# A change to a kernel

A Trainium2 kernel in raw Bass. Each change is traced through the code before it is run; then its result is given, and at the end why.

## The inputs

From the reference program:

~~~python
D_MODEL = 1024
BATCH = 1
SEQ = 1024
DEPTH = 1
MIX_WIDTH = D_MODEL
ATT_WIDTH = MIX_WIDTH // 2
SSD_WIDTH = MIX_WIDTH - ATT_WIDTH
DA_HEADS = 4
DA_HEAD_DIM = ATT_WIDTH // (2 * DA_HEADS)
DA_V_DIM = 2 * DA_HEAD_DIM
ROPE_THETA = 10000.0
Q_BLOCK = 128
SSD_HEAD_DIM = 64
SSD_HEADS = SSD_WIDTH // SSD_HEAD_DIM
SSD_GROUPS = 2
SSD_STATE = 128
SSD_CONV = 4
SSD_CHUNK = 128
PEER_HEADS = 8
PEER_NKEYS = 128
PEER_EXPERTS = PEER_NKEYS * PEER_NKEYS
PEER_TOPK = 16
PEER_DKEY = 256
PEER_TOKEN_BLOCK = 128
LN_EPS = 1e-5
RMS_EPS = 1e-5
QK_COLS = DA_HEADS * 2 * DA_HEAD_DIM
V_COLS = DA_HEADS * DA_V_DIM
SSD_BC = SSD_GROUPS * SSD_STATE
CONV_CH = SSD_WIDTH + 2 * SSD_BC
SPLIT_SIZES = [QK_COLS, QK_COLS, V_COLS, SSD_WIDTH, CONV_CH, SSD_HEADS]
IN_COLS = sum(SPLIT_SIZES)
kernel_name = 'hymba_diffattn_ssd_peer_deepnorm'
~~~

The reference program's inputs, by name, type and shape:

~~~text
x: float32 [1, 1024, 1024]
positions: int32 [1, 1024]
w_in: float32 [1, 1024, 3080]
w_out: float32 [1, 1024, 1024]
lambda_q1: float32 [1, 64]
lambda_k1: float32 [1, 64]
lambda_q2: float32 [1, 64]
lambda_k2: float32 [1, 64]
subln_g: float32 [1, 128]
conv_w: float32 [1, 4, 1024]
conv_b: float32 [1, 1024]
dt_bias: float32 [1, 8]
a_log: float32 [1, 8]
d_skip: float32 [1, 8]
ssd_norm_g: float32 [1, 512]
ln1_g: float32 [1, 1024]
ln1_b: float32 [1, 1024]
peer_wq: float32 [1, 1024, 2048]
peer_keys: float32 [1, 8, 2, 128, 128]
peer_u: float32 [1, 16384, 1024]
peer_v: float32 [1, 16384, 1024]
ln2_g: float32 [1, 1024]
ln2_b: float32 [1, 1024]
~~~

## The kernel

This version passes the check below. Parts that the changes do not touch are left out, as marked.

~~~python
import math
from contextlib import ExitStack
import numpy as np
import concourse.bass as bass
from concourse import mybir
F32 = mybir.dt.float32
U32 = mybir.dt.uint32
I32 = mybir.dt.int32
ALU = mybir.AluOpType
ACT = mybir.ActivationFunctionType
AX = mybir.AxisListType
P = 128
ATT = SSD = 512
DA_HEADS = 4
DA_DIM = 64
DA_V = 128
HALF = DA_DIM // 2
SSD_HEADS = 8
SSD_DIM = 64
CONV = 4
# ... lines 21 to 28 left out
D = 1024
T = 1024
NT = T // P
KC = D // P
HEADS = 8
NKEYS = 128
DKEY = 256
TOPK = 16
SLOTS = HEADS * TOPK
RING = 8
DIAGS = 8
LAG = 2
# ... lines 41 to 48 stand in the diff
            return (to or ctx).enter_context(nc.sbuf_tensor(name, shape, dt))
        def sem(name):
            return ctx.enter_context(nc.semaphore(name))
        bank = [ctx.enter_context(nc.psum_tensor(f"bank{i}", [P, 512], F32)) for i in range(4)]
        wide = [ctx.enter_context(nc.psum_tensor(f"wide{i}", [P, 1024], F32)) for i in range(2)]
        bank += [w[:, i * 512:(i + 1) * 512] for w in wide for i in range(2)]
# ... lines 55 to 66 stand in the diff
        minus_lam = sb("minus_lam", [P, 1])
        const_ready = sem("const_ready")
        w_out_in = sem("w_out_in")
# ... lines 70 to 75 stand in the diff
        cw = sb("cw", [P, KC, CONV], to=scan)
        cb = sb("cb", [P, KC], to=scan)
# ... lines 78 to 80 left out
        lam_exp = sb("lam_exp", [P, 2], to=scan)
        pos_i = sb("pos_i", [P, NT], I32, to=scan)
# ... lines 83 to 89 stand in the diff
        per_head = [P, NT, SSD_HEADS]
        xs = sb("xs", [P, SSD], to=scan)
# ... lines 92 to 120 left out
        trig_ready = sem("trig_ready")
# ... lines 122 to 153 left out
        XT, BC, L, YO, ST, YD = bank[2], bank[3], bank[4], bank[5], bank[6], bank[7]
        flat = "p c h -> p (c h)"
# ... lines 156 to 164 left out
        with nc.Block() as block:
# ... lines 166 to 211 left out
            def _(pe):
# ... lines 213 to 259 left out
                for n, (kind, _) in enumerate(blocks):
# ... lines 261 to 287 left out
                    if n == 1:
                        pe.wait_ge(dt_in, 16).then_inc(dt_in, -16)
                        for t in range(NT):
                            for c in range(KC):
                                last = mm.matmul(BC[:, t * SSD_HEADS:(t + 1) * SSD_HEADS], xt[:, c, t * P:(t + 1) * P],
# ... lines 293 to 297 left out
            def _(act):
# ... lines 299 to 301 left out
                act.dma_start(cw[:], conv_w).then_inc(small_in, 16)
                act.dma_start(cb[:], conv_b).then_inc(small_in, 16)
                act.dma_start(w_dt[:], w_in[:, 3072:3072 + SSD_HEADS].rearrange("(c p) n -> p c n", p=P)).then_inc(dt_in, 16)
                for dst, src in ((bias_dt, dt_bias), (log_a, a_log), (skip, d_skip), (norm_g, ssd_norm_g)):
                    act.dma_start(dst[:], src.partition_broadcast(P)).then_inc(vecs_in, 16)
                for free in (*bank_free, xt_free, l_free):
                    act.sem_inc(free, 1)
# ... lines 309 to 315 stand in the diff
                    act.wait_ge(conv_ready, 1).then_inc(conv_ready, -1)
                    act_.activation(xbc[:, ch, CONV - 1:], conv[:], ACT.Silu, bias=cb[:, ch:ch + 1])
                    act.drain().then_inc(conv_free, 1)
                def evacuate(dst, func, group):
                    act.wait_ge(act_group, 1).then_inc(act_group, -1)
                    act_.activation(dst, bank[group % 2][:], func).then_inc(bank_free[group % 2], 1)
                for ch in range(KC):
                    for half in range(2):
                        at = CONV - 1 + half * 512
# ... lines 325 to 381 left out
            def _(dve):
# ... lines 383 to 392 left out
                full = [P, NT, HALF]
# ... lines 394 to 400 stand in the diff
                    dve.drain()
# ... lines 402 to 539 left out
        probs = sb("probs", [P, 3, 2, T])
        wt = sb("wt", [P, 2, NT, P])
        xtile = sb("xtile", [P, D])
        res = sb("res", [P, D])
        x1 = sb("x1", [P, D])
        x1t = sb("x1t_out", [P, KC, P])
        g1 = sb("g1", [P, D])
        b1 = sb("b1", [P, D])
# ... lines 548 to 553 stand in the diff
        av = sb("av", [P, DA_HEADS])
        ar = sb("ar", [P, DA_HEADS])
        stats = sb("stats1", [P, 2, 6])
# ... lines 557 to 562 stand in the diff
        mx_ready = [sem(f"mx_ready{i}") for i in range(2)]
        probs_ready = sem("probs_ready")
        w_ready = sem("w_ready")
        t_done = [sem(f"t_done{i}") for i in range(2)]
        t_free = [sem(f"t_free{i}") for i in range(2)]
# ... lines 568 to 576 left out
        op_free = sem("op_free")
# ... lines 578 to 585 left out
        x1t_ready = sem("x1t_ready")
# ... lines 587 to 593 stand in the diff
        with nc.Block() as block:
            @block.sync
# ... lines 596 to 602 stand in the diff
                    sp.dma_start(x1_dram[t * P:(t + 1) * P, :], x1[:]).then_inc(x1_landed, 16)
                    sp.wait_ge(x1t_ready, 1).then_inc(x1t_ready, -1)
                    sp.dma_start(x1t_dram[t * P:(t + 1) * P, :], x1t[:].rearrange("p c n -> p (c n)")).then_inc(x1t_landed, 16)
                sp.wait_ge(x1_landed, 16).then_inc(x1_landed, -16)
# ... lines 607 to 612 stand in the diff
                        pool.tensor_tensor(ar[:], av[:], half_neg[:], ALU.pow).then_inc(ar_ready, 1)
                    if tail(n, 10) is not None:
# ... lines 615 to 617 left out
            def _(pe):
                pe.wait_ge(w_out_in, 32)
                def scores(n):
                    t, h = divmod(n, DA_HEADS)
                    keys = (t + 1) * P
                    for c in range(2):
                        rows = slice(c * DA_DIM, (c + 1) * DA_DIM)
                        pe.wait_ge(sc_free[c], 1).then_inc(sc_free[c], -1)
                        for k0 in range(0, keys, 512):
                            k1 = min(keys, k0 + 512)
                            diagonal = k1 == keys
                            last = mm.matmul(SC[c][:, k0:k1], q_t[rows, h, t * P:(t + 1) * P], k_t[rows, h, k0:k1],
                                             start=True, stop=not diagonal)
                            if diagonal:
                                last = mm.matmul(SC[c][:, k1 - P:k1], ident[:], mask_qk[:], start=False, stop=True)
                        last.then_inc(sc_done[c], 1)
# ... lines 634 to 644 stand in the diff
                        pe.wait_ge(pv_free, 1).then_inc(pv_free, -1)
                    pe.wait_ge(wt_ready, 1).then_inc(wt_ready, -1)
                    for k in range(t + 1):
                        last = mm.matmul(PV[:, h * P:(h + 1) * P], wt[:, n % 2, k, :], val[:, k, h * P:(h + 1) * P],
                                         start=(k == 0), stop=(k == t))
                    if h == DA_HEADS - 1:
                        last.then_inc(pv_done, 1)
# ... lines 652 to 689 stand in the diff
                        for c in range(2):
# ... lines 691 to 693 left out
                            act.drain().then_inc(sc_free[c], 1)
                        act.sem_inc(probs_ready, 1)
# ... lines 696 to 706 stand in the diff
                        act_.activation(att[:], PV[:], ACT.Copy)
# ... lines 708 to 733 stand in the diff
                for n in range(last_step + 1):
                    if n < items:
                        keys = (n // DA_HEADS + 1) * P
                        for c in range(2):
                            dve.wait_ge(sc_done[c], 1).then_inc(sc_done[c], -1)
# ... lines 739 to 742 left out
                    if 1 <= n < items + 1:
                        m = n - 1
                        keys = (m // DA_HEADS + 1) * P
# ... lines 746 to 784 left out
                    if tail(n, 11) is not None:
# ... lines 786 to 790 left out
                        vec.tensor_tensor(x1[:], x1[:], g1[:], ALU.mult)
                        dve.drain()
# ... lines 793 to 798 stand in the diff
    dve.drain()
# ... lines 800 to 803 left out
    vec.tensor_scalar(tmp, tmp, -0.5, 1.5, ALU.mult, ALU.add)
# ... lines 805 to 811 stand in the diff
        def ps(name, shape):
            return ctx.enter_context(nc.psum_tensor(name, shape, F32))
        def sem(name):
            return ctx.enter_context(nc.semaphore(name))
        wq = sb("wq", [P, KC, HEADS * DKEY])
        keys = sb("keys", [P, HEADS * 2 * NKEYS])
# ... lines 818 to 822 left out
        b2 = sb("b2", [P, D])
# ... lines 824 to 830 stand in the diff
        coef_v = sb("coef_v", [P, 2, TOPK])
        dots = sb("dots", [P, 2, TOPK])
        gelu = sb("gelu", [P, 2, TOPK])
        rsum = sb("rsum", [P, 1])
        zero = sb("zero2", [P, 512])
# ... lines 836 to 858 stand in the diff
        var = sb("var2", [P, 1])
# ... lines 860 to 862 left out
        q_ps = ps("q_ps", [P, 512])
        qt_ps = ps("qt_ps", [P, 512])
        sc_ps = ps("sc_ps", [P, 512])
        weights_in = sem("weights_in2")
# ... lines 867 to 877 left out
        ids_ready = sem("ids_ready")
        q_done = sem("q_done")
        q_copied = sem("q_copied")
        qt_done = sem("qt_done")
        qt_copied = sem("qt_copied")
        sc_done = sem("sc_done")
        sc_free = sem("sc_free")
        top_ready = sem("top_ready")
        top_free = sem("top_free")
# ... lines 887 to 898 left out
        consts = sem("consts2")
# ... lines 900 to 906 stand in the diff
            body(NT, False, True, True)
            body(NT + 1, False, False, True)
        def groups(eng, more, ended, sums, group, turn):
# ... lines 910 to 912 left out
            if more:
                with eng.Fori(1, HEADS // 2) as half:
                    for par in range(2):
                        group(half * 2 + par, par, sums)
# ... lines 917 to 925 stand in the diff
                    sp.dma_start(x1t_sel[:].rearrange("p c n -> p (c n)"),
                                 x1t_dram[bass.ds(r * P, P), :]).then_inc(sel_in, 16)
                if u:
                    sp.wait_ge(xu_free, 1).then_inc(xu_free, -1)
                    sp.dma_start(x1_u[:], x1_dram[bass.ds((r - 1) * P, P), :]).then_inc(xu_in, 16)
# ... lines 931 to 940 stand in the diff
            round_(NT + 1, False, False, True)
# ... lines 942 to 948 stand in the diff
            for m, diagonal in ((ident, 1.0), (alpha_ident, ALPHA)):
                pool.affine_select(out=m[:], in_=m[:], compare_op=ALU.not_equal, fill=diagonal, base=0,
                                   pattern=[[-1, P]], channel_multiplier=1).then_inc(consts, 1)
# ... lines 952 to 955 left out
            def round_(r, sel, u, ended):
                def group(g, par, v):
                    if u:
                        pool.wait_ge(ids_ready, 1).then_inc(ids_ready, -1)
                        pool.tensor_copy(ids_u[:, par, :], ids_all[:, bass.ds(((r - 1) * HEADS + g) * TOPK, TOPK)])\
                            .then_inc(pool_step, 1)
                        pool.wait_ge(pool_step, 1).then_inc(pool_step, -1)
                    if v:
                        pool.tensor_copy(ids_v[:, par, :], ids_all[:, bass.ds(((r - 1) * HEADS + g - LAG) * TOPK, TOPK)])\
                            .then_inc(pool_step, 1)
                        pool.wait_ge(pool_step, 1).then_inc(pool_step, -1)
                    for j in range(TOPK):
                        slot = j % RING
                        if u:
                            pool.wait_ge(u_free, 1).then_inc(u_free, -1)
                            gather(u_ring, slot, peer_u, ids_u, par, j, u_landed)
                        if v:
                            pool.wait_ge(v_free, 1).then_inc(v_free, -1)
                            gather(v_ring, slot, peer_v, ids_v, par, j, v_landed)
                if u or ended:
                    groups(pool, u, ended, u, group, lambda: None)
            rounds(pool, round_)
        @block.tensor
        def _(pe):
# ... lines 980 to 989 stand in the diff
                            last = nc.tensor.matmul(acc[c][:], zero[:, 0:P], zero[:], start=False, stop=True, skip_group_check=True)
                        last.then_inc(acc_done, 1)
                    if u:
                        pe.wait_ge(xu_for_pe, 1).then_inc(xu_for_pe, -1)
                        pe.wait_ge(acc_free, 1).then_inc(acc_free, -1)
                        for c in range(2):
                            last = nc.tensor.matmul(acc[c][:], alpha_ident[:], x1_u[:, c * 512:(c + 1) * 512],
                                                    start=True, stop=False, skip_group_check=True)
                        last.then_inc(opened, 1)
                def group(g, par, v):
# ... lines 1000 to 1012 left out
                    if sel:
                        for c in range(KC):
                            last = nc.tensor.matmul(q_ps[:, 0:DKEY], x1t_sel[:, c, :], wq[:, c, bass.ds(g * DKEY, DKEY)],
                                                    start=(c == 0), stop=(c == KC - 1))
                        last.then_inc(q_done, 1)
                    if v:
                        add_rows(4, 8)
# ... lines 1020 to 1026 stand in the diff
                    if sel:
# ... lines 1028 to 1034 stand in the diff
                        add_rows(12, 16)
                groups(pe, sel or u, ended, u, group, turn)
            rounds(pe, round_)
        @block.scalar
        def _(act):
            act.sem_inc(sel_free, 1)
            act.sem_inc(top_free, 1)
            act.wait_ge(consts, 3)
            def round_(r, sel, u, ended):
                def turn():
                    if ended:
                        act.wait_ge(var_ready, 1).then_inc(var_ready, -1)
                        nc.scalar.activation(std[:], var[:], ACT.Sqrt).then_inc(std_ready, 1)
                def group(g, par, v):
                    def diagonals(j0, j1):
                        for j in range(j0, j1):
                            act.wait_ge(diag_free, 1).then_inc(diag_free, -1)
                            nc.scalar.activation(diag[:, j % DIAGS, :], ident[:], ACT.Copy,
                                                 scale=coef_v[:, par, j:j + 1]).then_inc(diag_ready, 1)
                    if v:
                        act.wait_ge(coef_ready, 1).then_inc(coef_ready, -1)
                        nc.scalar.activation(coef_v[:, par, :], coef_all[:, bass.ds(((r - 1) * HEADS + g - LAG) * TOPK, TOPK)], ACT.Copy)
                        act.drain()
# ... lines 1058 to 1075 stand in the diff
                groups(act, sel or u, ended, u, group, turn)
                if sel:
                    act.sem_inc(sel_free, 1)
            rounds(act, round_)
        @block.vector
        def _(dve):
            vec = nc.vector
            dve.sem_inc(u_free, RING)
            dve.sem_inc(sc_free, 1)
            dve.sem_inc(xu_free, 1)
            dve.sem_inc(acc_free, 1)
            dve.sem_inc(diag_free, DIAGS - 1)
# ... lines 1088 to 1143 stand in the diff
                    dve.sem_inc(xu_for_pe, 1)
                if isinstance(r, int) and r == NT:
                    dve.wait_ge(top_free, 1).then_inc(top_free, -1)
                def group(g, par, v):
# ... lines 1148 to 1154 stand in the diff
                                                     ALU.mult, ALU.add, dots[:, par, j:j + 1]).then_inc(u_free, 1)
                    if u:
                        dve.drain().then_inc(dots_ready, 1)
                        at = bass.ds(((r - 1) * HEADS + g) * TOPK, TOPK)
# ... lines 1159 to 1187 left out
                if u:
                    dve.wait_ge(opened, 1).then_inc(opened, -1)
                    dve.sem_inc(xu_free, 1)
            rounds(dve, round_)
_INS = ['x', 'x_t', 'positions', 'w_in', 'w_out', 'lambda_q1', 'lambda_k1', 'lambda_q2', 'lambda_k2', 'subln_g', 'conv_w',
        'conv_b', 'dt_bias', 'a_log', 'd_skip', 'ssd_norm_g', 'ln1_g', 'ln1_b', 'peer_wq', 'peer_keys', 'peer_u', 'peer_v',
        'ln2_g', 'ln2_b']
def build(nc, x, x_t, positions, w_in, w_out, lambda_q1, lambda_k1, lambda_q2, lambda_k2, subln_g, conv_w, conv_b, dt_bias,
# ... lines 1196 to 1204 stand in the diff
    a = {name: np.asarray(v)[0] for name, v in inputs.items()}
# ... lines 1206 to 1219 left out
~~~

## The check

Each version is built for the chip and then run in the instruction-level simulator with its race detector on. The run must end, and the outputs must be finite and agree with the reference within bounds. A version can fail by a data race, a semaphore race, a deadlock, NaN or inf, wrong values, a read of memory that it has not written, or a refusal by the build. The simulator fills memory that was never written with NaN and refuses most reads of bytes that still belong to an earlier tile. The race detector takes semaphore waits and drains, with what follows from them, as order. Queue order serves between TensorE's matmuls and transposes, except in the row-tile case below; on another engine it does not order a compute instruction's write after an earlier compute instruction's read, whatever the distance. It also counts as data races, when nothing orders them, two engines on one PSUM bank and 32-partition quadrant, reads included; two matmuls from different row tiles of one tiling mode into one bank and quadrant; and two Pool instructions in which different Q7 cores both read or both write the same 16 partitions, the cores being counted from each operand's start partition. A wait on an engine's compute instruction covers its earlier compute instructions. Most reads of SBUF or PSUM bytes last written under another tensor's name are refused, padding included.

## Change 1, to the kernel above

~~~diff
--- before.py
+++ after.py
@@ -41,8 +41,76 @@
 ALPHA = 2.0 ** 0.25
 LN_EPS = 1e-5
 NEG = -3.0e38
+class Choice:
+    def __init__(self, sb, tag):
+        def buf(name, shape, dt=F32):
+            return sb(name + tag, shape, dt)
+        self.q_sb = buf("q_sb", [P, DKEY])
+        self.qt_sb = buf("qt_sb", [P, 2, P])
+        self.val = buf("val", [P, 2, TOPK])
+        self.idx = buf("idx", [P, 2, TOPK], U32)
+        self.idx_f = buf("idx_f", [P, 2, TOPK])
+        self.work = buf("work", [P, 2, NKEYS])
+        self.cand = buf("cand", [P, TOPK, TOPK])
+        self.cand2 = buf("cand2", [P, TOPK * TOPK])
+        self.top = buf("top", [P, TOPK])
+        self.neg_max = buf("neg_max", [P, 1])
+        self.pos = buf("pos", [P, TOPK], U32)
+        self.ab = buf("ab", [P, 2, TOPK], U32)
+        self.ab_f = buf("ab_f", [P, 2, TOPK])
+        self.onehot = buf("onehot", [P, 2, TOPK, TOPK])
+        self.picked = buf("picked", [P, 2, TOPK])
+        self.iota16 = buf("iota16", [P, TOPK])
+        self.iota_i = buf("iota_i", [P, TOPK], I32)
+def choose_experts(vec, dve, b, scores, ids, sc_done, sc_free, top_free, top_ready):
+    dve.wait_ge(sc_done, 1).then_inc(sc_done, -1)
+    for c in range(2):
+        s = scores[:, c * NKEYS:(c + 1) * NKEYS]
+        vec.max(b.val[:, c, 0:8], s)
+    dve.drain()
+    for c in range(2):
+        s = scores[:, c * NKEYS:(c + 1) * NKEYS]
+        vec.max_index(b.idx[:, c, 0:8], b.val[:, c, 0:8], s)
+        vec.match_replace(b.work[:, c, :], b.val[:, c, 0:8], s, NEG)
+    dve.drain().then_inc(sc_free, 1)
+    for c in range(2):
+        vec.max(b.val[:, c, 8:16], b.work[:, c, :])
+    dve.drain()
+    for c in range(2):
+        vec.max_index(b.idx[:, c, 8:16], b.val[:, c, 8:16], b.work[:, c, :])
+    vec.tensor_tensor(b.cand[:], b.val[:, 0, :].unsqueeze(2).broadcast_to([P, TOPK, TOPK]),
+                      b.val[:, 1, :].unsqueeze(1).broadcast_to([P, TOPK, TOPK]), ALU.add)
+    dve.drain()
+    vec.tensor_copy(b.idx_f[:], b.idx[:])
+    dve.wait_ge(top_free, 1).then_inc(top_free, -1)
+    flat = b.cand[:].rearrange("p a b -> p (a b)")
+    vec.max(b.top[:, 0:8], flat)
+    dve.drain()
+    vec.max_index(b.pos[:, 0:8], b.top[:, 0:8], flat)
+    vec.match_replace(b.cand2[:], b.top[:, 0:8], flat, NEG)
+    dve.drain()
+    vec.max(b.top[:, 8:16], b.cand2[:])
+    vec.tensor_scalar(b.neg_max[:], b.top[:, 0:1], -1.0, None, ALU.mult)
+    dve.drain().then_inc(top_ready, 1)
+    vec.max_index(b.pos[:, 8:16], b.top[:, 8:16], b.cand2[:])
+    dve.drain()
+    vec.tensor_scalar(b.ab[:, 0, :], b.pos[:], 4, None, ALU.logical_shift_right)
+    vec.tensor_scalar(b.ab[:, 1, :], b.pos[:], TOPK - 1, None, ALU.bitwise_and)
+    dve.drain()
+    vec.tensor_copy(b.ab_f[:], b.ab[:])
+    dve.drain()
+    full = [P, 2, TOPK, TOPK]
+    vec.tensor_tensor(b.onehot[:], b.ab_f[:].unsqueeze(3).broadcast_to(full),
+                      b.iota16[:].unsqueeze(1).unsqueeze(1).broadcast_to(full), ALU.is_equal)
+    dve.drain()
+    vec.tensor_tensor(b.onehot[:], b.onehot[:], b.idx_f[:].unsqueeze(2).broadcast_to(full), ALU.mult)
+    dve.drain()
+    vec.tensor_reduce(b.picked[:], b.onehot[:], AX.X, ALU.add)
+    dve.drain()
+    return vec.scalar_tensor_tensor(out=ids, in0=b.picked[:, 0, :],
+                             scalar=float(NKEYS), in1=b.picked[:, 1, :], op0=ALU.mult, op1=ALU.add)
 def build_mixer(nc, x, x_t, positions, w_in, w_out, lambdas, subln_g, conv_w, conv_b, dt_bias, a_log,
-                d_skip, ssd_norm_g, ln1_g, ln1_b, x1_dram, x1t_dram):
+                d_skip, ssd_norm_g, ln1_g, ln1_b, x1_dram, x1t_dram, peer_wq, keys_t, ids_first, exp_first):
     vec, act_, mm = nc.vector, nc.scalar, nc.tensor
     with ExitStack() as ctx:
         def sb(name, shape, dt=F32, to=None):
@@ -55,12 +123,10 @@
         ident = sb("ident", [P, P])
         upper = sb("upper", [P, P])
         ones = sb("ones", [P, P])
-        mask_sl = sb("mask_sl", [P, 4, P])
         mask_qk = sb("mask_qk", [P, P])
         q_t = sb("q_t", [P, DA_HEADS, T])
         k_t = sb("k_t", [P, DA_HEADS, T])
         val = sb("val1", [P, NT, ATT])
-        xt = sb("xt", [P, KC, T])
         w_ring = sb("w_ring", [P, 2, KC, 512])
         half_neg = sb("half_neg", [P, 4])
         lam = sb("lam", [P, 1])
@@ -70,6 +136,8 @@
         z = sb("z", [P, NT, SSD])
         step = sem("pool_step1")
         scan = ExitStack()
+        mask_sl = sb("mask_sl", [P, 4, P], to=scan)
+        xt = sb("xt", [P, KC, T], to=scan)
         xbc = sb("xbc", [P, KC, CONV - 1 + T], to=scan)
         dt_raw = sb("dt_raw", [P, NT * SSD_HEADS], to=scan)
         w_dt = sb("w_dt", [P, KC, SSD_HEADS], to=scan)
@@ -83,7 +151,7 @@
         pos_f = sb("pos_f", [P, NT], to=scan)
         freq = sb("freq", [P, HALF], to=scan)
         ang = sb("ang", [P, NT, HALF], to=scan)
-        turns = sb("turns", [P, 2, NT, HALF], to=scan)
+        whole = sb("whole", [P, NT, HALF], to=scan)
         trig = sb("trig", [P, 2, NT, HALF], to=scan)
         roped = sb("roped", [P, 2, ATT], to=scan)
         prod = sb("prod", [P, 2, ATT // 2], to=scan)
@@ -309,7 +377,7 @@
                 act.wait_ge(small_in, 16 * 7)
                 act.wait_ge(vecs_in, 64)
                 act.wait_ge(turns_ready, 1).then_inc(turns_ready, -1)
-                act_.activation(trig[:], turns[:], ACT.Sin).then_inc(trig_ready, 1)
+                act_.activation(trig[:], trig[:], ACT.Sin).then_inc(trig_ready, 1)
                 act.wait_ge(lam_ready, 1).then_inc(lam_ready, -1)
                 act_.activation(lam_exp[:], lam_dot[:], ACT.Exp).then_inc(lam_exped, 1)
                 def smooth(ch):
@@ -394,7 +462,7 @@
                 vec.tensor_tensor(ang[:], pos_f[:].unsqueeze(2).broadcast_to(full), freq[:].unsqueeze(1).broadcast_to(full), ALU.mult)
                 dve.drain()
                 for i, quarter in enumerate((0.25, 0.0)):
-                    t, n = turns[:, i], trig[:, i]
+                    t, n = trig[:, i], whole[:]
                     vec.tensor_scalar(n, ang[:], 1 / TURN, quarter, ALU.mult, ALU.add)
                     dve.drain()
                     vec.tensor_scalar(n, n, ROUND, None, ALU.add)
@@ -548,6 +616,7 @@
         att = sb("att", [P, ATT])
         att_sq = sb("att_sq", [P, ATT])
         sub_g = sb("sub_g", [P, DA_V])
+        mix_t = sb("mix_t", [P, KC, P])
         mx = sb("mx", [P, 2, 2])
         rsum = sb("rsum1", [P, 3, 2])
         rinv = sb("rinv", [P, 2])
@@ -557,6 +626,21 @@
         mv = sb("mv1", [P, 2])
         var = sb("var1", [P, 1])
         rstd = sb("rstd1", [P, 1])
+        b = Choice(sb, "_first")
+        x1t_first = sb("x1t_first", [P, KC, P])
+        wq_head = sb("wq_head", [P, 2, KC, DKEY])
+        keys_head = sb("keys_head", [P, 2, DKEY])
+        wq_in = [sem(f"wq_in{i}") for i in range(2)]
+        wq_free = sem("wq_free")
+        x1t_first_ready = sem("x1t_first_ready")
+        q_done = sem("q_done1")
+        q_copied = sem("q_copied1")
+        qt_done = sem("qt_done1")
+        qt_copied = sem("qt_copied1")
+        head_scored = sem("head_scored")
+        top_free = sem("top_free1")
+        top_ready = sem("top_ready1")
+        iota_ready = sem("iota_ready")
         norm_in = sem("norm_in")
         sc_done = [sem(f"sc_done{i}") for i in range(2)]
         sc_free = [sem(f"sc_free{i}1") for i in range(2)]
@@ -587,7 +671,11 @@
         x1t_landed = sem("x1t_landed")
         SC, TP, PV, OP = wide, bank[0:2], bank[2], bank[3]
         items = NT * DA_HEADS
-        last_step = items - 1 + 12
+        CHOICE = 15
+        last_step = CHOICE + DA_HEADS * (HEADS - 1) + 3
+        def choice(n, lag):
+            g, rest = divmod(n - CHOICE - lag, DA_HEADS)
+            return g if rest == 0 and 0 <= g < HEADS else None
         def tail(n, lag):
             t, rest = divmod(n - lag, DA_HEADS)
             return t if rest == 0 and 0 <= t < NT else None
@@ -596,7 +684,16 @@
             def _(sp):
                 for dst, src in ((g1, ln1_g), (b1, ln1_b), (sub_g, subln_g)):
                     sp.dma_start(dst[:], src.partition_broadcast(P)).then_inc(norm_in, 16)
+                def load_head(g):
+                    sp.dma_start(wq_head[:, g % 2, :, :],
+                                 peer_wq[:, g * DKEY:(g + 1) * DKEY].rearrange("(c p) n -> p c n", p=P)).then_inc(wq_in[g % 2], 16)
+                    sp.dma_start(keys_head[:, g % 2, :], keys_t[:, g * DKEY:(g + 1) * DKEY]).then_inc(wq_in[g % 2], 16)
+                for g in range(2):
+                    load_head(g)
                 for t in range(NT):
+                    if t >= 2:
+                        sp.wait_ge(wq_free, 1).then_inc(wq_free, -1)
+                        load_head(t)
                     sp.wait_ge(xtile_free, 1).then_inc(xtile_free, -1)
                     sp.dma_start(xtile[:], x[t * P:(t + 1) * P, :]).then_inc(xtile_in, 16)
                     sp.wait_ge(x1_ready, 1).then_inc(x1_ready, -1)
@@ -607,6 +704,7 @@
                 sp.wait_ge(x1t_landed, 16).then_inc(x1t_landed, -16)
             @block.gpsimd
             def _(pool):
+                pool.iota(b.iota_i[:], [[1, TOPK]], base=0, channel_multiplier=0).then_inc(iota_ready, 1)
                 for n in range(last_step + 1):
                     if tail(n, 7) is not None:
                         pool.wait_ge(av_ready, 1).then_inc(av_ready, -1)
@@ -634,11 +732,11 @@
                 def turn(n):
                     t = n // DA_HEADS
                     pe.wait_ge(w_ready, 1).then_inc(w_ready, -1)
-                    for b in range(t // 4 + 1):
-                        pe.wait_ge(t_free[b], 1).then_inc(t_free[b], -1)
-                        for k in range(4 * b, min(4 * b + 4, t + 1)):
-                            last = mm.transpose(TP[b][:, (k % 4) * P:(k % 4 + 1) * P], probs[:, n % 3, 0, k * P:(k + 1) * P], ident[:])
-                        last.then_inc(t_done[b], 1)
+                    for h2 in range(t // 4 + 1):
+                        pe.wait_ge(t_free[h2], 1).then_inc(t_free[h2], -1)
+                        for k in range(4 * h2, min(4 * h2 + 4, t + 1)):
+                            last = mm.transpose(TP[h2][:, (k % 4) * P:(k % 4 + 1) * P], probs[:, n % 3, 0, k * P:(k + 1) * P], ident[:])
+                        last.then_inc(t_done[h2], 1)
                 def weigh(n):
                     t, h = divmod(n, DA_HEADS)
                     if h == 0:
@@ -652,38 +750,60 @@
                 for n in range(last_step + 1):
                     if n < items:
                         scores(n)
+                    if (g := choice(n, 0)) is not None:
+                        if g == 0:
+                            pe.wait_ge(x1t_first_ready, 1)
+                        pe.wait_ge(wq_in[g % 2], 32).then_inc(wq_in[g % 2], -32)
+                        pe.wait_ge(op_free, 1).then_inc(op_free, -1)
+                        for c in range(KC):
+                            last = mm.matmul(OP[:, 0:DKEY], x1t_first[:, c, :], wq_head[:, g % 2, c, :],
+                                             start=(c == 0), stop=(c == KC - 1))
+                        last.then_inc(q_done, 1)
+                    if choice(n, 1) is not None:
+                        pe.wait_ge(q_copied, 1).then_inc(q_copied, -1)
+                        for c in range(2):
+                            last = mm.transpose(OP[:, DKEY + c * P:DKEY + (c + 1) * P], b.q_sb[:, c * P:(c + 1) * P], ident[:])
+                        last.then_inc(qt_done, 1)
+                    if (g := choice(n, 2)) is not None:
+                        pe.wait_ge(qt_copied, 1).then_inc(qt_copied, -1)
+                        for c in range(2):
+                            last = mm.matmul(OP[:, c * NKEYS:(c + 1) * NKEYS], b.qt_sb[:, c, :],
+                                             keys_head[:, g % 2, c * NKEYS:(c + 1) * NKEYS], start=True, stop=True)
+                        last.then_inc(head_scored, 1)
+                        pe.sem_inc(wq_free, 1)
                     if 2 <= n < items + 2:
                         turn(n - 2)
                     if 3 <= n < items + 3:
                         weigh(n - 3)
                     if tail(n, 9) is not None:
                         pe.wait_ge(att_ready, 1).then_inc(att_ready, -1)
-                        for b, src in ((0, att[:]), (1, z[:, tail(n, 9), :])):
-                            pe.wait_ge(t_free[b], 1).then_inc(t_free[b], -1)
+                        for h2, src in ((0, att[:]), (1, z[:, tail(n, 9), :])):
+                            pe.wait_ge(t_free[h2], 1).then_inc(t_free[h2], -1)
                             for i in range(4):
-                                last = mm.transpose(TP[b][:, i * P:(i + 1) * P], src[:, i * P:(i + 1) * P], ident[:])
-                            last.then_inc(t_done[b], 1)
+                                last = mm.transpose(TP[h2][:, i * P:(i + 1) * P], src[:, i * P:(i + 1) * P], ident[:])
+                            last.then_inc(t_done[h2], 1)
                     if (t := tail(n, 10)) is not None:
                         pe.wait_ge(mix_ready, 1).then_inc(mix_ready, -1)
                         for half in range(2):
                             pe.wait_ge(op_free, 1).then_inc(op_free, -1)
                             for c in range(KC):
-                                last = mm.matmul(OP[:], xt[:, c, t * P:(t + 1) * P], w_ring[:, half, c, :],
+                                last = mm.matmul(OP[:], mix_t[:, c, :], w_ring[:, half, c, :],
                                                  start=(c == 0), stop=(c == KC - 1))
                             last.then_inc(op_done, 1)
                     if tail(n, 12) is not None:
                         pe.wait_ge(x1_turn, 1).then_inc(x1_turn, -1)
-                        for b in range(2):
-                            pe.wait_ge(t_free[b], 1).then_inc(t_free[b], -1)
+                        for h2 in range(2):
+                            pe.wait_ge(t_free[h2], 1).then_inc(t_free[h2], -1)
                             for i in range(4):
-                                at = (4 * b + i) * P
-                                last = mm.transpose(TP[b][:, i * P:(i + 1) * P], x1[:, at:at + P], ident[:])
-                            last.then_inc(t_done[b], 1)
+                                at = (4 * h2 + i) * P
+                                last = mm.transpose(TP[h2][:, i * P:(i + 1) * P], x1[:, at:at + P], ident[:])
+                            last.then_inc(t_done[h2], 1)
             @block.scalar
             def _(act):
                 for s in (*t_free, *sc_free, pv_free):
                     act.sem_inc(s, 1)
                 act.sem_inc(x1t_landed, 16)
+                act.sem_inc(top_free, 1)
                 for n in range(last_step + 1):
                     if n < items:
                         keys = (n // DA_HEADS + 1) * P
@@ -696,11 +816,11 @@
                     if 2 <= n < items + 2:
                         m = n - 2
                         t = m // DA_HEADS
-                        for b in range(t // 4 + 1):
-                            k0, k1 = 4 * b, min(4 * b + 4, t + 1)
-                            act.wait_ge(t_done[b], 1).then_inc(t_done[b], -1)
-                            act_.activation(wt[:, m % 2, k0:k1, :].rearrange("p k n -> p (k n)"), TP[b][:, 0:(k1 - k0) * P], ACT.Copy)
-                            act.drain().then_inc(t_free[b], 1)
+                        for h2 in range(t // 4 + 1):
+                            k0, k1 = 4 * h2, min(4 * h2 + 4, t + 1)
+                            act.wait_ge(t_done[h2], 1).then_inc(t_done[h2], -1)
+                            act_.activation(wt[:, m % 2, k0:k1, :].rearrange("p k n -> p (k n)"), TP[h2][:, 0:(k1 - k0) * P], ACT.Copy)
+                            act.drain().then_inc(t_free[h2], 1)
                         act.sem_inc(wt_ready, 1)
                     if tail(n, 6) is not None:
                         act.wait_ge(pv_done, 1).then_inc(pv_done, -1)
@@ -708,26 +828,41 @@
                         act.drain().then_inc(pv_free, 1)
                         act.sem_inc(att_copied, 1)
                     if (t := tail(n, 9)) is not None:
-                        for b in range(2):
-                            act.wait_ge(t_done[b], 1).then_inc(t_done[b], -1)
-                            act_.activation(xt[:, 4 * b:4 * b + 4, t * P:(t + 1) * P], TP[b][:].rearrange("p (i n) -> p i n", i=4),
-                                            ACT.Copy)
-                            act.drain().then_inc(t_free[b], 1)
+                        for h2 in range(2):
+                            act.wait_ge(t_done[h2], 1).then_inc(t_done[h2], -1)
+                            act_.activation(mix_t[:, 4 * h2:4 * h2 + 4, :].rearrange("p i n -> p (i n)"), TP[h2][:], ACT.Copy)
+                            act.drain().then_inc(t_free[h2], 1)
                         act.sem_inc(mix_ready, 1)
                     if tail(n, 12) is not None:
                         act.wait_ge(x1t_landed, 16).then_inc(x1t_landed, -16)
-                        for b in range(2):
-                            act.wait_ge(t_done[b], 1).then_inc(t_done[b], -1)
-                            act_.activation(x1t[:, 4 * b:4 * b + 4, :].rearrange("p i n -> p (i n)"), TP[b][:], ACT.Copy)
-                            act.drain().then_inc(t_free[b], 1)
+                        for h2 in range(2):
+                            act.wait_ge(t_done[h2], 1).then_inc(t_done[h2], -1)
+                            act_.activation(x1t[:, 4 * h2:4 * h2 + 4, :].rearrange("p i n -> p (i n)"), TP[h2][:], ACT.Copy)
+                            if n == 12:
+                                act_.activation(x1t_first[:, 4 * h2:4 * h2 + 4, :].rearrange("p i n -> p (i n)"), TP[h2][:], ACT.Copy)
+                            act.drain().then_inc(t_free[h2], 1)
+                        if n == 12:
+                            act.sem_inc(x1t_first_ready, 1)
                         act.sem_inc(x1t_ready, 1)
                         act.sem_inc(x1_free, 1)
+                    if choice(n, 0) is not None:
+                        act.wait_ge(q_done, 1).then_inc(q_done, -1)
+                        act_.activation(b.q_sb[:], OP[:, 0:DKEY], ACT.Copy).then_inc(q_copied, 1)
+                    if choice(n, 1) is not None:
+                        act.wait_ge(qt_done, 1).then_inc(qt_done, -1)
+                        act_.activation(b.qt_sb[:].rearrange("p c n -> p (c n)"), OP[:, DKEY:DKEY + 2 * P], ACT.Copy).then_inc(qt_copied, 1)
+                    if (g := choice(n, 3)) is not None:
+                        act.wait_ge(top_ready, 1).then_inc(top_ready, -1)
+                        act_.activation(exp_first[:, g * TOPK:(g + 1) * TOPK], b.top[:], ACT.Exp,
+                                        bias=b.neg_max[:, 0:1]).then_inc(top_free, 1)
             @block.vector
             def _(dve):
                 dve.sem_inc(op_free, 1)
                 dve.sem_inc(xtile_free, 1)
                 dve.sem_inc(x1_free, 1)
                 dve.sem_inc(x1_landed, 16)
+                dve.wait_ge(iota_ready, 1)
+                vec.tensor_copy(b.iota16[:], b.iota_i[:])
                 dve.wait_ge(norm_in, 48)
                 vec.tensor_scalar(sub_g[:], sub_g[:], 1.0 - LAMBDA_INIT, None, ALU.mult)
                 dve.drain()
@@ -793,6 +928,8 @@
                         vec.tensor_tensor(x1[:], x1[:], b1[:], ALU.add)
                         dve.drain().then_inc(x1_ready, 1)
                         dve.sem_inc(x1_turn, 1)
+                    if (g := choice(n, 2)) is not None:
+                        choose_experts(vec, dve, b, OP, ids_first[:, g * TOPK:(g + 1) * TOPK], head_scored, op_free, top_free, top_ready)
 def refine_rsqrt(nc, dve, out, var, std, tmp):
     vec = nc.vector
     vec.reciprocal(out, std)
@@ -805,7 +942,7 @@
     dve.drain()
     vec.tensor_tensor(out, out, tmp, ALU.mult)
     dve.drain()
-def build_experts(nc, x1_dram, x1t_dram, peer_wq, keys_t, peer_u, peer_v, ln2_g, ln2_b, out):
+def build_experts(nc, x1_dram, x1t_dram, ids_first, exp_first, peer_wq, keys_t, peer_u, peer_v, ln2_g, ln2_b, out):
     with ExitStack() as ctx:
         def sb(name, shape, dt=F32):
             return ctx.enter_context(nc.sbuf_tensor(name, shape, dt))
@@ -824,7 +961,6 @@
         y = sb("y", [P, D])
         ids_all = sb("ids_all", [P, NT * SLOTS], U32)
         exp_all = sb("exp_all", [P, NT * SLOTS])
-        sum_all = sb("sum_all", [P, NT * HEADS])
         coef_all = sb("coef_all", [P, NT * SLOTS])
         ids_u = sb("ids_u", [P, 2, TOPK], U32)
         ids_v = sb("ids_v", [P, 2, TOPK], U32)
@@ -836,23 +972,7 @@
         diag = sb("diag", [P, DIAGS, P])
         ident = sb("ident2", [P, P])
         alpha_ident = sb("alpha_ident", [P, P])
-        q_sb = sb("q_sb", [P, DKEY])
-        qt_sb = sb("qt_sb", [P, 2, P])
-        val = sb("val", [P, 2, TOPK])
-        idx = sb("idx", [P, 2, TOPK], U32)
-        idx_f = sb("idx_f", [P, 2, TOPK])
-        work = sb("work", [P, 2, NKEYS])
-        cand = sb("cand", [P, TOPK, TOPK])
-        cand2 = sb("cand2", [P, TOPK * TOPK])
-        top = sb("top", [P, TOPK])
-        neg_max = sb("neg_max", [P, 1])
-        pos = sb("pos", [P, TOPK], U32)
-        ab = sb("ab", [P, 2, TOPK], U32)
-        ab_f = sb("ab_f", [P, 2, TOPK])
-        onehot = sb("onehot", [P, 2, TOPK, TOPK])
-        picked = sb("picked", [P, 2, TOPK])
-        iota16 = sb("iota16", [P, TOPK])
-        iota_i = sb("iota_i", [P, TOPK], I32)
+        b = Choice(sb, "_later")
         stats = sb("stats", [P, 2, 6])
         mv = sb("mv", [P, 2])
         rstd = sb("rstd", [P, 1])
@@ -900,7 +1020,6 @@
         zero_ready = sem("zero_ready")
         pool_step = sem("pool_step")
         def rounds(eng, body):
-            body(0, True, False, False)
             body(1, True, True, False)
             with eng.Fori(2, NT) as r:
                 body(r, True, True, True)
@@ -917,9 +1036,6 @@
         block = ctx.enter_context(nc.Block())
         @block.sync
         def _(sp):
-            sp.dma_start(keys[:], keys_t).then_inc(weights_in, 16)
-            for c in range(KC):
-                sp.dma_start(wq[:, c, :], peer_wq[c * P:(c + 1) * P, :]).then_inc(weights_in, 16)
             def round_(r, sel, u, ended):
                 if sel:
                     sp.wait_ge(sel_free, 1).then_inc(sel_free, -1)
@@ -931,10 +1047,12 @@
                 if ended:
                     sp.wait_ge(y_ready, 1).then_inc(y_ready, -1)
                     sp.dma_start(out[bass.ds((r - 2) * P, P), :], y[:]).then_inc(y_free, 16)
-            round_(0, True, False, False)
+            round_(1, True, True, False)
+            sp.dma_start(keys[:], keys_t).then_inc(weights_in, 16)
+            for c in range(KC):
+                sp.dma_start(wq[:, c, :], peer_wq[c * P:(c + 1) * P, :]).then_inc(weights_in, 16)
             sp.dma_start(g2[:], ln2_g.partition_broadcast(P)).then_inc(ln2_in, 16)
             sp.dma_start(b2[:], ln2_b.partition_broadcast(P)).then_inc(ln2_in, 16)
-            round_(1, True, True, False)
             with sp.Fori(2, NT) as r:
                 round_(r, True, True, True)
             round_(NT, False, True, True)
@@ -942,7 +1060,7 @@
             sp.wait_ge(y_free, 16)
         @block.gpsimd
         def _(pool):
-            pool.iota(iota_i[:], [[1, TOPK]], base=0, channel_multiplier=0).then_inc(consts, 1)
+            pool.iota(b.iota_i[:], [[1, TOPK]], base=0, channel_multiplier=0).then_inc(consts, 1)
             pool.memset(ident[:], 0.0).then_inc(pool_step, 1)
             pool.memset(alpha_ident[:], 0.0).then_inc(pool_step, 1)
             pool.wait_ge(pool_step, 2).then_inc(pool_step, -2)
@@ -980,10 +1098,11 @@
             pe.sem_inc(v_free, RING)
             pe.wait_ge(consts, 3)
             pe.wait_ge(zero_ready, 1)
-            pe.wait_ge(weights_in, 16 * (KC + 1))
             def round_(r, sel, u, ended):
                 if sel:
                     pe.wait_ge(sel_in, 16).then_inc(sel_in, -16)
+                if isinstance(r, int) and sel:
+                    pe.wait_ge(weights_in, 16 * (KC + 1))
                 def turn():
                     if ended:
                         for c in range(2):
@@ -1020,7 +1139,7 @@
                     if sel:
                         pe.wait_ge(q_copied, 1).then_inc(q_copied, -1)
                         for c in range(2):
-                            last = nc.tensor.transpose(qt_ps[:, c * P:(c + 1) * P], q_sb[:, c * P:(c + 1) * P], ident[:])
+                            last = nc.tensor.transpose(qt_ps[:, c * P:(c + 1) * P], b.q_sb[:, c * P:(c + 1) * P], ident[:])
                         last.then_inc(qt_done, 1)
                     if v:
                         add_rows(8, 12)
@@ -1028,7 +1147,7 @@
                         pe.wait_ge(qt_copied, 1).then_inc(qt_copied, -1)
                         pe.wait_ge(sc_free, 1).then_inc(sc_free, -1)
                         for c in range(2):
-                            last = nc.tensor.matmul(sc_ps[:, c * NKEYS:(c + 1) * NKEYS], qt_sb[:, c, :],
+                            last = nc.tensor.matmul(sc_ps[:, c * NKEYS:(c + 1) * NKEYS], b.qt_sb[:, c, :],
                                                     keys[:, bass.ds(g * 2 * NKEYS + c * NKEYS, NKEYS)], start=True, stop=True)
                         last.then_inc(sc_done, 1)
                     if v:
@@ -1058,18 +1177,18 @@
                         diagonals(0, 8)
                     if sel:
                         act.wait_ge(q_done, 1).then_inc(q_done, -1)
-                        nc.scalar.activation(q_sb[:], q_ps[:, 0:DKEY], ACT.Copy).then_inc(q_copied, 1)
+                        nc.scalar.activation(b.q_sb[:], q_ps[:, 0:DKEY], ACT.Copy).then_inc(q_copied, 1)
                     if v:
                         diagonals(8, 12)
                     if sel:
                         act.wait_ge(qt_done, 1).then_inc(qt_done, -1)
-                        nc.scalar.activation(qt_sb[:].rearrange("p c n -> p (c n)"), qt_ps[:, 0:2 * P], ACT.Copy).then_inc(qt_copied, 1)
+                        nc.scalar.activation(b.qt_sb[:].rearrange("p c n -> p (c n)"), qt_ps[:, 0:2 * P], ACT.Copy).then_inc(qt_copied, 1)
                     if v:
                         diagonals(12, 16)
                     if sel:
                         act.wait_ge(top_ready, 1).then_inc(top_ready, -1)
-                        nc.scalar.activation(exp_all[:, bass.ds((r * HEADS + g) * TOPK, TOPK)], top[:], ACT.Exp,
-                                             bias=neg_max[:, 0:1]).then_inc(top_free, 1)
+                        nc.scalar.activation(exp_all[:, bass.ds((r * HEADS + g) * TOPK, TOPK)], b.top[:], ACT.Exp,
+                                             bias=b.neg_max[:, 0:1]).then_inc(top_free, 1)
                     if u:
                         act.wait_ge(dots_ready, 1).then_inc(dots_ready, -1)
                         nc.scalar.activation(gelu[:, par, :], dots[:, par, :], ACT.Gelu).then_inc(gelu_ready, 1)
@@ -1088,56 +1207,11 @@
             dve.sem_inc(y_free, 16)
             vec.memset(zero[:], 0.0).then_inc(zero_ready, 1)
             dve.wait_ge(consts, 3)
-            vec.tensor_copy(iota16[:], iota_i[:])
+            vec.tensor_copy(b.iota16[:], b.iota_i[:])
+            vec.tensor_copy(ids_all[:, 0:SLOTS], ids_first[:])
+            vec.tensor_copy(exp_all[:, 0:SLOTS], exp_first[:])
             dve.drain()
-            def choose(r, g):
-                dve.wait_ge(sc_done, 1).then_inc(sc_done, -1)
-                for c in range(2):
-                    s = sc_ps[:, c * NKEYS:(c + 1) * NKEYS]
-                    vec.max(val[:, c, 0:8], s)
-                dve.drain()
-                for c in range(2):
-                    s = sc_ps[:, c * NKEYS:(c + 1) * NKEYS]
-                    vec.max_index(idx[:, c, 0:8], val[:, c, 0:8], s)
-                    vec.match_replace(work[:, c, :], val[:, c, 0:8], s, NEG)
-                dve.drain().then_inc(sc_free, 1)
-                for c in range(2):
-                    vec.max(val[:, c, 8:16], work[:, c, :])
-                dve.drain()
-                for c in range(2):
-                    vec.max_index(idx[:, c, 8:16], val[:, c, 8:16], work[:, c, :])
-                vec.tensor_tensor(cand[:], val[:, 0, :].unsqueeze(2).broadcast_to([P, TOPK, TOPK]),
-                                  val[:, 1, :].unsqueeze(1).broadcast_to([P, TOPK, TOPK]), ALU.add)
-                dve.drain()
-                vec.tensor_copy(idx_f[:], idx[:])
-                dve.wait_ge(top_free, 1).then_inc(top_free, -1)
-                flat = cand[:].rearrange("p a b -> p (a b)")
-                vec.max(top[:, 0:8], flat)
-                dve.drain()
-                vec.max_index(pos[:, 0:8], top[:, 0:8], flat)
-                vec.match_replace(cand2[:], top[:, 0:8], flat, NEG)
-                dve.drain()
-                vec.max(top[:, 8:16], cand2[:])
-                vec.tensor_scalar(neg_max[:], top[:, 0:1], -1.0, None, ALU.mult)
-                dve.drain().then_inc(top_ready, 1)
-                vec.max_index(pos[:, 8:16], top[:, 8:16], cand2[:])
-                dve.drain()
-                vec.tensor_scalar(ab[:, 0, :], pos[:], 4, None, ALU.logical_shift_right)
-                vec.tensor_scalar(ab[:, 1, :], pos[:], TOPK - 1, None, ALU.bitwise_and)
-                dve.drain()
-                vec.tensor_copy(ab_f[:], ab[:])
-                dve.drain()
-                full = [P, 2, TOPK, TOPK]
-                vec.tensor_tensor(onehot[:], ab_f[:].unsqueeze(3).broadcast_to(full),
-                                  iota16[:].unsqueeze(1).unsqueeze(1).broadcast_to(full), ALU.is_equal)
-                dve.drain()
-                vec.tensor_tensor(onehot[:], onehot[:], idx_f[:].unsqueeze(2).broadcast_to(full), ALU.mult)
-                dve.drain()
-                vec.tensor_reduce(picked[:], onehot[:], AX.X, ALU.add)
-                dve.drain()
-                vec.scalar_tensor_tensor(out=ids_all[:, bass.ds((r * HEADS + g) * TOPK, TOPK)], in0=picked[:, 0, :],
-                                         scalar=float(NKEYS), in1=picked[:, 1, :], op0=ALU.mult, op1=ALU.add)\
-                    .then_inc(ids_ready, 1)
+            dve.sem_inc(ids_ready, HEADS)
             def round_(r, sel, u, ended):
                 if u:
                     dve.wait_ge(xu_in, 16).then_inc(xu_in, -16)
@@ -1148,7 +1222,8 @@
                     for j in range(TOPK):
                         slot = j % RING
                         if sel and j == 13:
-                            choose(r, g)
+                            choose_experts(vec, dve, b, sc_ps, ids_all[:, bass.ds((r * HEADS + g) * TOPK, TOPK)],
+                                           sc_done, sc_free, top_free, top_ready).then_inc(ids_ready, 1)
                         if u:
                             dve.wait_ge(u_landed[slot], (((r - 1) * HEADS + g) * (TOPK // RING) + j // RING + 1) * 16)
                             vec.tensor_tensor_reduce(u_ring[:, slot, :], u_ring[:, slot, :], x1_u[:], 1.0, 0.0,
@@ -1196,9 +1271,10 @@
           a_log, d_skip, ssd_norm_g, ln1_g, ln1_b, peer_wq, peer_keys, peer_u, peer_v, ln2_g, ln2_b, out):
     x1_dram = nc.dram_tensor("x1_rows", (T, D), F32).ap()
     x1t_dram = nc.dram_tensor("x1_tiles_t", (T, D), F32).ap()
-    build_mixer(nc, x, x_t, positions, w_in, w_out, (lambda_q1, lambda_k1, lambda_q2, lambda_k2), subln_g, conv_w, conv_b,
-                dt_bias, a_log, d_skip, ssd_norm_g, ln1_g, ln1_b, x1_dram, x1t_dram)
-    build_experts(nc, x1_dram, x1t_dram, peer_wq, peer_keys, peer_u, peer_v, ln2_g, ln2_b, out)
+    with nc.sbuf_tensor("ids_first", [P, SLOTS], U32) as ids_first, nc.sbuf_tensor("exp_first", [P, SLOTS], F32) as exp_first:
+        build_mixer(nc, x, x_t, positions, w_in, w_out, (lambda_q1, lambda_k1, lambda_q2, lambda_k2), subln_g, conv_w, conv_b,
+                    dt_bias, a_log, d_skip, ssd_norm_g, ln1_g, ln1_b, x1_dram, x1t_dram, peer_wq, peer_keys, ids_first, exp_first)
+        build_experts(nc, x1_dram, x1t_dram, ids_first, exp_first, peer_wq, peer_keys, peer_u, peer_v, ln2_g, ln2_b, out)
 def kernel(**inputs):
     import concourse.bacc as _bacc
     from concourse.bass_utils import run_bass_kernel_spmd as _run
~~~

### Trace

1. The hunks in order.
- `Choice` and `choose_experts` become module level; the chooser takes its scores, ids and four semaphores as arguments.
- `build_mixer` gains `peer_wq`, `keys_t`, `ids_first`, `exp_first`. `mask_sl` and `xt` move into the `scan` stack. `turns` becomes `whole` (one half), and the sine runs in place on `trig`.
- New after the scan: `mix_t`, `Choice(sb, "_first")`, `x1t_first`, `wq_head` and `keys_head` (two slots each), and semaphores `wq_in[2]`, `wq_free`, `x1t_first_ready`, `q_done`, `q_copied`, `qt_done`, `qt_copied`, `head_scored`, `top_free`, `top_ready`, `iota_ready`.
- The mixer loop runs to 15 + 28 + 3 = 46. SP loads head weights; PE, ACT and DVE get choice steps on bank `OP`. Loop variable `b` becomes `h2`.
- Experts: round 0 and `sum_all` go, weight loads follow round 1 on SP, and the first ids and exps are copied in, with `ids_ready` raised by `HEADS`.

2. Do choice steps and the output projection collide in `OP`? Choice lags 0, 1, 2 fall at n = 15+4g, 16+4g, 17+4g; `tail(n, 10)` falls at n = 10+4t, so 14, 18, 22. PE takes `op_free` at n = 15 and the chooser returns it at n = 17 by `dve.drain().then_inc(sc_free, 1)`, which is `op_free`. The two halves at n = 18 take it next. Within a head, the transposes wait `q_copied` and the score matmuls wait `qt_copied`, so ACT has left the bank each time. DVE reads after `head_scored`. At n = 45 the last head (g = 7) frees it. No two engines meet there.

3. Is there a wait cycle? At n = 15 PE needs `x1t_first_ready`, raised by ACT at n = 12 after the copies and a drain, then `wq_in[0]` at 32. ACT answers `q_done` at the end of its step 15; its earlier waits there are `mx_ready`, which DVE raises from `scores(15)`, and the `turn(13)` products; PE makes those scores and products in step 15 without needing `q_copied`. At n = 16 PE waits `q_copied`, and at 17 `qt_copied`, both from the end of ACT's previous step. ACT takes `top_ready` at n = 18, after DVE's choice at 17. `top_free` starts at 1 and returns at 18, before the choice at 21. No cycle shows in the printed lines.

4. SP order: heads 0 and 1 are loaded first. At t = 2 SP waits `wq_free`, given by PE at n = 17, then loads x rows for tile 2, whose projection is at n = 18. At t = 7 the grant is from g = 5 at n = 37, before n = 38. Eight grants, six taken. Each slot gets 32 from two DMAs and PE takes 32 off before granting, so counts for g and g+2 do not mix.

5. Does the grant prove that the slot has been read? The release lines are:
`last = mm.matmul(OP[:, c * NKEYS:(c + 1) * NKEYS], b.qt_sb[:, c, :], keys_head[:, g % 2, ...]`
`last.then_inc(head_scored, 1)`
`pe.sem_inc(wq_free, 1)`
The weights half is safe: the q matmuls reading `wq_head` raised `q_done`, ACT copied, and PE waited `q_copied` before this point. The keys half is different. The two score matmuls read `keys_head[:, g % 2]` and only the last carries `head_scored`. The grant is a separate sequencer increment, with no drain and no wait on `head_scored` in front.

6. The Trainium skill's PSUM page says that a sequencer-only instruction such as a semaphore operation waits just for earlier instructions to be dispatched, not completed, and that an increment on a trailing nop is no completion signal; a drain or the engine instruction itself must carry it. So for g = 0, SP can pass `sp.wait_ge(wq_free, 1)` with the matmuls still reading slot 0, and `load_head(2)` writes `keys_head[:, 0, :]` by DMA. The DMA of `wq_head` precedes it on the queue, but the DMA page gives no order to two DMAs, and it would not order PE anyway. SP waits on nothing else after `head_scored` before this write. The same happens for g = 1 to 5. In the printed code, the other bare `sem_inc`s that release data stand behind a drain (`act.drain()...; act.sem_inc(wt_ready, 1)`) or behind a wait. The check's rule that a wait covers an engine's earlier instructions applies to an engine's instruction; this one is the sequencer's. The write is unordered with the read.

7. `whole`: both passes of `enumerate((0.25, 0.0))` now use one buffer, so pass 1's first `vec.tensor_scalar(n, ang[:], ...)` overwrites what pass 0 last read. Before, each pass had its own half. Whether a drain stands between lies in lines left out, so nothing is claimed.

8. `mix_t` is one tile deep. ACT rewrites it at n = 13 after `t_done` from transposes which PE issued after the n = 10 matmuls, so the wait covers them. `x1t_first` is written once. `q_sb` is rewritten after `q_done` of the next head, which follows the transposes; `qt_sb` likewise after `qt_done`. `b.val` and the other choice buffers are rewritten after the chooser's drains, `b.top` and `b.neg_max`, which ACT reads too, also after the wait on `top_free`. `iota16` waits `iota_ready`, and later drains come before its use.

9. Experts: DVE copies `ids_first` and `exp_first` under those names, written by DVE and ACT before the mixer's Block ends, then drains and raises `ids_ready` by 8, one for each group of Pool's round 1. PE waits the weights at r = 1, the only integer round with `sel`, and SP queues them right after round 1's loads. `x1t_sel` loads for r = 1 follow `sel_free`, raised by ACT. The gather thresholds start from (r-1) and stay right.

10. Space: the scan phase gains 1 KiB from `ids_first` and `exp_first` and loses 1 KiB with `turns` to `whole`. After it, roughly 34 KiB is added while 34 KiB (`xt`, `mask_sl`) has been freed. The total cannot be formed from the printed lines. Operands are legal: Pool touches only SBUF, and matmul outputs stay in one bank.

11. Weighing: the standing fault is the undrained `pe.sem_inc(wq_free, 1)`, which leaves the `keys_head` reload unordered with the score matmuls, found first at g = 0 and `load_head(2)`. The shared `whole` points to the same class if no drain closes it. A data race is expected. The chief doubt is whether the detector counts PE's increment as covering its earlier matmuls.

Verdict before the run: it fails with a data race (chance of passing: 33 in 100).

### Result

The version failed with a data race.

~~~text
RaceCondition: Single-core race (core 0)
WRITE(keys_head) without proper synchronization with prior op READ(keys_head) which is PE instruction #925, but this WRITE is only synchronized with PE instructions through #918. The current op is SDMA packets on HWDGE queue of SP (qSPDynamicHW) engines 0,1,2,3,4,5,6,7,8,9,10,11,12,13,14,15 (#37 on engine 0).
Prior Instruction I-2511 :  PE Matmult out=[dt.float32@bank3_set:[[512, 128], [1, 128]]] in=[dt.float32@keys_head_set:[[512, 128], [1, 128]], dt.float32@qt_sb_first_set:[[256, 128], [1, 128]]] start_tensor_calc=True stop_tensor_calc=True tile_size=(128, 128) tile_position=(0, 0) 
Current Instruction I-2094 :  SP DMACopy out=[dt.float32@keys_head_set:[[512, 128], [1, 256]]] in=[dt.float32@in_peer_keys_dram_set+512:[[2048, 128], [1, 256]]] queue=qSPDynamicHW mode=Copy oob_is_err=True cce_op=AluOpType.bypass single_packet=False ant_dge_precooked=True  update:S[wq_in0]+=16
~~~

## Trying a fix

Steps 5 and 6 found this fault: the WRITE is `load_head(2)` on `keys_head`, the READ is PE #925, a score matmul, and ordering through #918 stops short of it. The grant must follow `head_scored`; DVE already waits there, so DVE grants.

~~~diff
--- before.py
+++ after.py
@@ -771,5 +771,4 @@
                                              keys_head[:, g % 2, c * NKEYS:(c + 1) * NKEYS], start=True, stop=True)
                         last.then_inc(head_scored, 1)
-                        pe.sem_inc(wq_free, 1)
                     if 2 <= n < items + 2:
                         turn(n - 2)
@@ -931,4 +930,5 @@
                     if (g := choice(n, 2)) is not None:
                         choose_experts(vec, dve, b, OP, ids_first[:, g * TOPK:(g + 1) * TOPK], head_scored, op_free, top_free, top_ready)
+                        dve.sem_inc(wq_free, 1)
 def refine_rsqrt(nc, dve, out, var, std, tmp):
     vec = nc.vector
~~~

The chooser waits for the last score matmul, which covers both key reads and the earlier weight reads, before DVE raises `wq_free`. Eight grants still meet six takes. For tile 2 the grant comes at n = 17, ahead of the projection at n = 18, so no wait cycle appears. The remaining risk is a fault that the stopped run hid, in the later mixer steps or the experts. A pass is likely. Chance of passing: 82 in 100.

The patched version passed the check.

The run shows that the reported data race is gone and that the check finds no second fault; the version was not run on a chip. The patch cures the fault: DVE's increment follows its wait on `head_scored`. What it gives up is that the refill waits for the chooser's wait on `top_free` and its drains up to the last, although the slot's last read ends with the score matmuls. The closing `scalar_tensor_tensor` is not covered by the bare `dve.sem_inc(wq_free, 1)`, and need not be, because it does not touch the slot. A PE drain before the old increment would be another place to mend.

## Why change 1 failed

The deciding rule is the Trainium skill's PSUM page: a semaphore operation is a sequencer instruction, which waits for earlier ones to be dispatched, not completed. Before the change `keys` and `wq` were loaded once and never refilled, so no read needed protection from a later write. A chip is exposed as well: by that page the bare increment does not order the reload after the read, and SP waits for nothing else that would; how often data would be corrupted was not measured.

The trace in hindsight. The forecast was right, and by the real cause: steps 5 and 6 decide the case and hold. Step 7 rested on left-out lines; the patched version keeps the shared `whole` and passes, so the detector found no race there. Step 11's doubt, whether PE's bare increment covers earlier matmuls for the detector, is settled: it does not. Step 10 formed no space total; since the failing and the patched version were both built and run, space did not refuse them.

To carry over. When a buffer that compute instructions read is refilled by a DMA or by another engine, check that the increment that frees it rides on the last reading instruction or a later compute instruction of the same engine, or follows a drain of that engine or a wait that covers the read. A bare `sem_inc` after a matmul, with no such drain or wait in between, gives none of these.
